# A change to a kernel

A Trainium2 kernel in raw Bass for eight cores. Each change is traced through the code before it is run; then its result is given, and at the end why.

## The inputs

From the reference program:

~~~python
D_MODEL = 2048
BATCH = 4
SEQ = 2048
DEPTH = 1
DEC_BATCH = 128
DEC_SEQ = 8
PAST_LEN = 16384
POOL_WINDOWS = (2, 4, 8, 16)
POOL_MAX = 16
D_POOL = D_MODEL // 2
POOL_GROUP = D_POOL // 4
POOL_OUT_GROUP = D_MODEL // 4
N_HEADS = 8
DK = 128
DV = 256
D_QK = N_HEADS * DK
D_V = N_HEADS * DV
RET_CHUNK = 128
ROPE_BASE = 10000.0
D_FF = 5632
CONV_K = 3
EPS = 1e-6
IN_SPLITS = (D_POOL, D_QK, D_QK, D_V, D_V, D_MODEL, D_MODEL)
N_IN = sum(IN_SPLITS)
def setup_inputs(seed: int = 0) -> dict:
    key = jax.random.key(seed)
    ks = jax.random.split(key, 20)
    f32 = jnp.float32
    nrm = lambda k, s: jax.random.normal(k, s, f32)
    return {
        "x_prompt": nrm(ks[0], (BATCH, SEQ, D_MODEL)),
        "x_sample": nrm(ks[1], (DEC_BATCH, DEC_SEQ, D_MODEL)),
        "state_pool": nrm(ks[2], (DEC_BATCH, POOL_MAX - 1, D_POOL)),
        "state_ret": 0.1 * nrm(ks[3], (DEC_BATCH, N_HEADS, DK, DV)),
        "state_conv": nrm(ks[4], (DEC_BATCH, CONV_K - 1, 2 * D_FF)),
        "g_pre_mix": 1.0 + 0.02 * nrm(ks[5], (D_MODEL,)),
        "w_in": nrm(ks[6], (D_MODEL, N_IN)) * D_MODEL ** -0.5,
        "w_pool": nrm(ks[7], (4, POOL_GROUP, POOL_OUT_GROUP)) * POOL_GROUP ** -0.5,
        "pool_scale": 1.0 + 0.1 * nrm(ks[8], (D_MODEL,)),
        "gn_gain": 1.0 + 0.02 * nrm(ks[9], (D_V,)),
        "w_out": nrm(ks[10], (D_MODEL, D_MODEL)) * D_MODEL ** -0.5,
        "g_post_mix": 1.0 + 0.02 * nrm(ks[11], (D_MODEL,)),
        "g_pre_ffn": 1.0 + 0.02 * nrm(ks[12], (D_MODEL,)),
        "w_up": nrm(ks[13], (D_MODEL, 2 * D_FF)) * D_MODEL ** -0.5,
        "conv_w": nrm(ks[14], (CONV_K, 2 * D_FF)) * CONV_K ** -0.5,
        "conv_b": 0.01 * nrm(ks[15], (2 * D_FF,)),
        "w_down": nrm(ks[16], (D_FF, D_MODEL)) * D_FF ** -0.5,
        "g_post_ffn": 1.0 + 0.02 * nrm(ks[17], (D_MODEL,)),
    }
~~~

## The kernel

This version passes the check below. Parts that the changes do not touch are left out, as marked.

~~~python
from contextlib import ExitStack
import numpy as np
import concourse.bass as bass
import concourse.mybir as mybir
from concourse.bass_utils import run_bass_kernel_spmd
F32 = mybir.dt.float32
BF16 = mybir.dt.bfloat16
AF = mybir.ActivationFunctionType
ALU = mybir.AluOpType
D = 2048
NIN = 11264
DFF = 5632
# ... lines 13 to 15 left out
EPS = 1e-6
NJ = 44
# ... lines 18 to 21 left out
CTX, SMP = 0, 9
LOOP = [9, 0, 1, 2, 3, 4, 5, 6, 7, 8]
NF = 1154
SUB = [(0, 386), (386, 770), (770, 1154)]
# ... lines 26 to 32 left out
    def up(self, key=None, n=1):
        self.count += n
        if key is not None:
            self.value[key] = self.count
        return n
# ... lines 38 to 46 left out
        self.met = {}
    def wait_ge(self, sem, key):
        self.reach(sem, sem.at(key, self.numbering))
    def wait_own(self, sem):
        self.reach(sem, sem.count)
# ... lines 52 to 55 left out
def bc(ap, pos, n):
    dims = [list(d) for d in ap.ap]
    dims.insert(1 + pos, [0, n])
    return bass.AP(ap.tensor, ap.offset, dims)
def cols_of(ti):
    return (0, 2) if ti == CTX else (2 + 128 * (ti - 1), 2 + 128 * ti)
# ... lines 62 to 108 left out
        for c in range(3):
            steps.append(("a", (fc, c)))
        steps.append(("m", fc))
    return steps
# ... lines 113 to 119 stand in the diff
               [[0, 1, 2], [3], [4], [5], [6], [7], [8]]]
def ot_bank(n):
    return 4 if n == 0 else 3 if n >= 8 else 2
def down_slot(i):
    return (i + 10) % 16
def build_program():
    nc = bass.Bass("TRN2", target_bir_lowering=False)
    def din(name, shape):
        return nc.dram_tensor(name, list(shape), F32, kind="ExternalInput").ap()
    def dout(name, shape):
        return nc.dram_tensor(name, list(shape), F32, kind="ExternalOutput").ap()
    xall = din("xall", [2048, D])
    xs = din("xs", [128, D])
    sp_in = din("sp", [4, 120, 2, 256])
    spraw = din("spraw", [16, 15, 1024])
    sr = din("sr", [16, H, DK, DV])
    sc_in = din("sc", [128, 88, 34])
    wk_in = din("wk", [2, 2, 128, 4096])
    wqk_in = din("wqk", [4, 2, 128, 4096])
    wv_in = din("wv", [4, 2, 128, 4096])
    wu_in = din("wu", [4, 128, 4096])
    wg_in = din("wg", [4, 12, 128, 2048])
    wp_in = din("wp", [4, 128, 1024])
# ... lines 143 to 149 stand in the diff
    cs_in = din("cs", [17, 128, 128])
    bands_in = din("bands", [4, 128, 512])
    bandh_in = din("bandh", [4, 120, 256])
    x1d = nc.dram_tensor("x1d", [9, 128, D], F32).ap()
    fgd = nc.dram_tensor("fgd", [9, 128, 1536], F32).ap()
    y_main = dout("y_main", [1024, D])
    y_s = dout("y_s", [128, D])
# ... lines 157 to 162 left out
    with es:
        A = {}
        def place(base, limit, *parts):
            o = base
            for name, nbytes in parts:
                A[name] = o
                o += (nbytes + 31) // 32 * 32
            assert o <= limit, (parts[0][0], o, limit)
            return o
        B_HT, B_MT, B_MISC, B_W, B_F, TOTAL = 0, 40960, 77888, 143936, 209472, 212800
        place(B_HT, B_MT, ("hT", 40960))
        place(B_MT, B_MISC, ("mT", 36928))
        place(B_F, TOTAL, ("tab", 2080), ("identb", 256), ("stat", 512), ("gns", 256))
        place(B_W, B_F, ("QK", 16384), ("Vw", 16384), ("Uw", 8192), ("G", 6 * 4096))
        place(B_W, B_F, ("WO", 65536))
        place(B_MT, B_MISC, ("hT0", 28672))
        place(A["G"], B_F, ("x0", 8192), ("x1", 8192), ("x2", 8192))
        place(B_MISC, B_W, ("t1", 2048), ("t2", 2048), ("cs", 5120), ("htok", 28672), ("kp", 14336), ("cs0", 3584),
              ("xa0", 4096), ("xa1", 4096), ("dt2", 224))
        place(A["htok"], B_W, ("mask0", 2048), ("mask1", 2048), ("u", 5120), ("zT", 4640), ("Rf", 2048), ("Rbf", 1024),
              ("qk0", 1024), ("qk1", 1024), ("qkT0", 1024), ("qkT1", 1024), ("v0", 1024), ("v1", 1024), ("vS", 1024),
              ("STm0", 512), ("STm1", 512), ("kpp0", 512), ("kpp1", 512), ("kS", 512), ("on0", 1024), ("on1", 1024),
# ... lines 185 to 191 stand in the diff
              ("cv1", 4 * NCV), ("cv2", 4 * NCV), ("scT", 88 * 136))
        place(A["ur0"], B_F, ("GD", 8192), ("fs0", 2048), ("fs1", 2048), ("fs2", 2048), ("junk", 1024),
              ("fx0", 8192), ("dx0", 8192), ("fx2", 8192))
        A["fx1"] = A["hT"] + 6 * 4096
        A["dx1"] = A["hT"] + 8 * 4096
        arena = es.enter_context(nc.sbuf_tensor("arena", [128, TOTAL // 4], F32))
        ps = es.enter_context(nc.psum_tensor("ps", [128, 4096], F32))
        def V(name, nbytes, dt=F32, pat=None, boff=0, **kw):
            o = A[name] + boff
            ap = arena[:, o // 4:(o + nbytes) // 4]
            if dt == BF16:
                ap = ap.bitcast(BF16)
            if pat:
                ap = ap.rearrange(pat, **kw)
            return ap
        def PSf(b0, nb=1):
            return ps[:, b0 * 512:(b0 + nb) * 512]
        def PSb(b0, nb=1):
            return ps[:, b0 * 512:(b0 + nb) * 512].bitcast(BF16)
        def PH(half):
            return ps[:, half * 256:(half + 1) * 256]
        def S(name):
            return Sem(es.enter_context(nc.semaphore(name)))
        p_tr, p_k, p_M, p_qk, p_v, p_u, p_R, p_att, p_g, p_out, p_h2, p_up, p_dn = map(S, (
            "p_tr", "p_k", "p_M", "p_qk", "p_v", "p_u", "p_R", "p_att", "p_g", "p_out", "p_h2", "p_up", "p_dn"))
        v_nrm, v_hT, v_rot0, v_M, v_rot, v_st, v_gn, v_uo, v_m, v_b, v_h2, v_cv, v_dn = map(S, (
            "v_nrm", "v_hT", "v_rot0", "v_M", "v_rot", "v_st", "v_gn", "v_uo", "v_m", "v_b", "v_h2", "v_cv", "v_dn"))
        a_nrm, a_M, a_v, a_u, a_kpp, a_T, a_st, a_gn, a_z, a_cast, a_sg, a_b, a_cv, a_gl, a_dn = map(S, (
            "a_nrm", "a_M", "a_v", "a_u", "a_kpp", "a_T", "a_st", "a_gn", "a_z", "a_cast", "a_sg", "a_b", "a_cv",
            "a_gl", "a_dn"))
        d_tab, d_ident, d_cs0, d_cs, d_band, d_wpool, d_u, d_nr, d_np, d_sc0, d_sc, d_nc, d_misc, d_gb = map(S, (
            "d_tab", "d_ident", "d_cs0", "d_cs", "d_band", "d_wpool", "d_u", "d_nr", "d_np", "d_sc0", "d_sc", "d_nc", "d_misc",
            "d_gb"))
        d_x = [S("d_x%d" % i) for i in range(3)]
        d_ht = [S("d_ht%d" % i) for i in range(7)]
        d_wk = [[S("d_wk%d_%d" % (b, h)) for h in range(2)] for b in range(2)]
        d_qk = [S("d_qk%d" % i) for i in range(2)]
        d_v = [S("d_v%d" % i) for i in range(2)]
        d_g = [S("d_g%d" % i) for i in range(6)]
        d_mask = [S("d_mask%d" % i) for i in range(2)]
# ... lines 232 to 237 stand in the diff
        d_up = [S("d_up%d" % i) for i in range(3)]
        d_dn = [S("d_dn%d" % i) for i in range(16)]
        d_fg = [S("d_fg%d" % i) for i in range(3)]
        d_fx = [S("d_fx%d" % i) for i in range(3)]
        d_dx = [S("d_dx%d" % i) for i in range(2)]
        d_y = [S("d_y%d" % i) for i in range(3)]
        every = ([p_tr, p_k, p_M, p_qk, p_v, p_u, p_R, p_att, p_g, p_out, p_h2, p_up, p_dn, v_nrm, v_hT, v_rot0, v_M,
# ... lines 245 to 257 stand in the diff
        psT = tab[:, 48:64]
        rowmask = tab[:, 64:80]
        epsd = tab[:, 80:96].rearrange("p (a h) -> p a h", a=2)
        zeta = tab[:, 96:112].rearrange("p (a h) -> p a h", a=2)
        dtab = tab[:, 112:168].rearrange("p (t h) -> p t h", t=7)
        convtab = tab[:, 168:520].rearrange("p (j c) -> p j c", c=4)
        identb = V("identb", 256, BF16)
        stat = V("stat", 512)
# ... lines 266 to 293 left out
        on = [V("on%d" % i, 1024, BF16) for i in range(2)]
# ... lines 295 to 302 left out
        Rb = [V("Rb", 1024, BF16, "p (h v) -> p h v", boff=1024 * i, h=2) for i in range(4)]
        kppm = [V("kppm", 512, BF16, "p (h n) -> p h n", boff=512 * i, h=2) for i in range(2)]
        sret, sgr, sga = (V(nm, 4 * NF) for nm in ("sret", "sr", "sa"))
        bx = [V("bx%d" % i, 8192) for i in range(2)]
# ... lines 307 to 312 stand in the diff
        cv = [V("cv%d" % i, 4 * NCV) for i in range(3)]
        scT = V("scT", 88 * 136, F32, "p (j c) -> p j c", c=34)
        actT = V("actT", NJ * 2304, BF16, "p (j n) -> p j n", j=NJ)
        DS = [V("hT", 4096, BF16, "p (k n) -> p k n", boff=4096 * i, k=4) for i in range(10)]
# ... lines 317 to 332 left out
        def tensor_program(e, w):
            freed = {}
            def claim(*halves):
                for hf in halves:
                    for dep in freed.get(hf, ()):
                        w.wait_ge(*dep)
            def release(halves, *deps):
                for hf in halves:
                    freed[hf] = deps
            def transpose_x(idx):
                pb = 4 + 2 * (idx % 2)
                src = htok[idx] if idx < 7 else xa[idx % 2]
                if idx < 7:
                    w.wait_ge(d_ht[idx], "all")
# ... lines 347 to 349 left out
                pv = PSb(pb, 2)
                for kc in range(16):
                    ins = e.transpose(out=pv[:, kc * 128:(kc + 1) * 128], in_=src[:, kc * 128:(kc + 1) * 128],
                                      identity=identb)
                ins.then_inc(p_tr.h, p_tr.up(idx))
                release(range(2 * pb, 2 * pb + 4), (v_hT, idx))
            def k_proj(blk, t):
# ... lines 357 to 359 left out
                for kc in range(16):
                    w.wait_ge(d_wk[blk][kc // 8], "all")
# ... lines 362 to 365 left out
            w.wait_ge(d_ident, "all")
# ... lines 367 to 390 left out
            for hp in range(4):
                for step, n in HP_STEPS:
# ... lines 393 to 431 left out
                    elif step == "tr":
                        w.wait_ge(v_rot, (hp, n))
                        claim(6, 7)
                        pv = PH(6).bitcast(BF16).rearrange("p (h n) -> p h n", h=4)
# ... lines 436 to 490 left out
                    elif step == "ot":
# ... lines 492 to 495 left out
                        pv = PH(2 * ob).bitcast(BF16)
                        for c in range(4):
                            ins = e.transpose(out=pv[:, c * 128:(c + 1) * 128], in_=src[:, c * 128:(c + 1) * 128],
                                              identity=identb)
                        ins.then_inc(p_att.h, p_att.up(("ot", hp, n)))
                        release((2 * ob, 2 * ob + 1), (a_T, ("ot", hp, n)))
                    elif step == "sv":
                        w.wait_ge(v_st, ("S", hp, 0))
# ... lines 504 to 526 left out
                    elif step == "g":
# ... lines 528 to 531 left out
                        c0, c1 = SUB[c]
# ... lines 533 to 540 left out
                    elif step == "a":
# ... lines 542 to 544 left out
                        c0, c1 = SUB[c]
                        w.wait_ge(a_z, (hp, 9))
                        w.wait_ge(d_wpool, hp)
                        claim(2 * bank, 2 * bank + 1)
                        for kc in range(2):
                            ins = e.matmul(ps[:, bank * 512:bank * 512 + c1 - c0],
                                           lhsT=wpool[:, kc, fc * 128:(fc + 1) * 128], rhs=zT[:, kc, c0:c1],
# ... lines 552 to 568 stand in the diff
                c0, c1 = cols_of(t)
                order = ([(kc, nb) for kc in range(16) for nb in (2, 3, 0, 1)] if t == 0 else
                         [(kc, nb) for nb in (2, 3, 0, 1) for kc in range(16)])
                for kc, nb in order:
                    w.wait_ge(d_wo[kc], "all")
                    w.wait_ge(v_m, ("m", kc // 4, kc % 4))
                    if kc == 0:
                        claim(2 * (base + nb), 2 * (base + nb) + 1)
                    ins = e.matmul(ps[0:nr, (base + nb) * 512:(base + nb + 1) * 512], lhsT=mT[:, kc, c0:c1],
# ... lines 578 to 590 stand in the diff
                k += 1
# ... lines 592 to 598 stand in the diff
                                   rhs=h2T[:, kc, c0:c1], start=(kc == 0), stop=(kc == 15))
                ins.then_inc(p_up.h, p_up.up((un, c)))
                release((2 * bank, 2 * bank + 1), (a_cv, (un, c)))
            k = 0
            for nb, groups in enumerate(DOWN_GROUPS):
                for gi, tiles in enumerate(groups):
                    banks = [(k + i) % 8 for i in range(len(tiles))]
                    k += len(tiles)
                    for kc in range(NJ):
                        pc = 11 * nb + kc // 4
                        w.wait_ge(d_dn[down_slot(pc)], pc)
# ... lines 610 to 623 left out
        def scalar_program(e, w):
            def norm(idx):
# ... lines 626 to 630 left out
                e.activation(out=dst, in_=xf[idx % 3], func=AF.Square, scale=RD,
                             accum_out=stat[:, 2 * idx:2 * idx + 1]).then_inc(a_nrm.h, a_nrm.up())
                w.wait_own(a_nrm)
                e.activation(out=stat[:, 2 * idx + 1:2 * idx + 2], in_=stat[:, 2 * idx:2 * idx + 1], func=AF.Sqrt,
                             scale=1.0, bias=EPS).then_inc(a_nrm.h, a_nrm.up(("sd", idx)))
                w.wait_ge(v_nrm, idx)
                w.wait_own(a_nrm)
                e.activation(out=dst, in_=xf[idx % 3], func=AF.Copy, scale=stat[:, 2 * idx + 1:2 * idx + 2]).then_inc(
                    a_nrm.h, a_nrm.up(("h", idx)))
            w.wait_ge(d_tab, "all")
            for t in range(7):
                w.wait_ge(d_ht[t], "all")
                w.wait_own(a_nrm)
                e.activation(out=xa[0], in_=htok[t], func=AF.Square, scale=RD,
                             accum_out=stat[:, 2 * t:2 * t + 1]).then_inc(a_nrm.h, a_nrm.up(("ss", t)))
            for idx in range(7, 11):
                norm(idx)
            for fc in range(16):
                w.wait_ge(p_M, (fc, 0))
                e.activation(out=Mall[:, 0:2, fc * 256:(fc + 1) * 256],
                             in_=PSf(2 * (fc % 2)).rearrange("p (q n) -> p q n", q=2), func=AF.Copy,
                             scale=gT[:, 0, fc:fc + 1]).then_inc(a_M.h, a_M.up(fc))
                if fc in TA_AFTER_M and TA_AFTER_M[fc] + 2 < 10:
                    norm(9 + TA_AFTER_M[fc])
            def deviation(hp, n):
                b = gns[n % 2]
                w.wait_ge(v_gn, ("var", hp, n))
                e.activation(out=b[:, 16:18], in_=b[:, 16:18], func=AF.Sqrt, scale=1.0, bias=0.0).then_inc(
                    a_gn.h, a_gn.up(("sd", hp, n)))
            def normalise(hp, n, half):
# ... lines 661 to 663 left out
                for h in range(2):
                    e.activation(out=dst[:, h * 256:(h + 1) * 256], in_=PH(half + h), func=AF.Identity,
                                 scale=b[:, 16 + h:17 + h], bias=b[:, 18 + h:19 + h]).then_inc(
                        a_gn.h, a_gn.up((hp, n)))
            for hp in range(4):
                for step, n in HP_STEPS:
# ... lines 670 to 679 left out
                    elif step == "tr":
                        w.wait_ge(v_rot, (hp, n))
                        dst = kS if n == 0 else kpp[n % 2]
                        for h in range(2):
                            e.activation(out=dst[:, h, :], in_=qk[n % 2][:, 2 + h, :], func=AF.Copy,
                                         scale=zeta[:, is_smp(n), 2 * hp + h:2 * hp + h + 1]).then_inc(
# ... lines 686 to 698 left out
                    elif step == "z":
                        w.wait_ge(p_att, ("z", hp, n))
                        c0, c1 = cols_of(ti)
                        e.copy(out=zT[:, :, c0:c1], in_=PH(6).rearrange("p (c n) -> p c n", c=2)[:, :, 0:c1 - c0]
                               ).then_inc(a_z.h, a_z.up((hp, n)))
                    elif step == "ot":
                        w.wait_ge(p_att, ("ot", hp, n))
                        c0, c1 = cols_of(ti)
                        pv = PH(2 * ot_bank(n)).bitcast(BF16).rearrange("p (c n) -> p c n", c=4)
                        e.copy(out=mT[:, 4 * hp:4 * hp + 4, c0:c1], in_=pv[:, :, 128 - (c1 - c0):128]).then_inc(
# ... lines 709 to 714 left out
                    elif step == "g":
                        fc, wh, c = n
                        c0, c1 = SUB[c]
# ... lines 718 to 727 left out
                        e.activation(out=(sret, sgr, sga)[wh][:, c0:c1],
                                     in_=ps[:, bank * 512:bank * 512 + c1 - c0], func=AF.Sigmoid).then_inc(
                            a_sg.h, a_sg.up((hp, fc, wh, c)))
            for t in range(10):
                nr = 2 if t == CTX else 128
                base = 4 * (t % 2)
                sa, sb = stat[0:nr, 40 + 4 * t:41 + 4 * t], stat[0:nr, 42 + 4 * t:43 + 4 * t]
                w.wait_ge(p_out, t)
                if t == 0:
# ... lines 737 to 744 stand in the diff
                w.wait_own(a_b)
                e.activation(out=stat[0:nr, 41 + 4 * t:42 + 4 * t], in_=sa, func=AF.Sqrt, scale=1.0, bias=EPS).then_inc(
                    a_b.h, a_b.up(("sd", t)))
                w.wait_ge(v_b, ("x1", t))
                w.wait_own(a_b)
                e.activation(out=bb[t % 2][0:nr, :], in_=bx[t % 2][0:nr, :], func=AF.Square, scale=RD,
                             accum_out=sb).then_inc(a_b.h, a_b.up())
# ... lines 752 to 769 stand in the diff
                k += 1
                c0, c1 = SUB[c]
                jidx = j + NJ * hf
                w2, bb_ = convtab[:, jidx, 2:3], convtab[:, jidx, 3:4]
                pb = ps[:, bank * 512:(bank + 1) * 512]
# ... lines 775 to 781 left out
                if c == 0:
                    e.copy(out=uu[:, 0:386], in_=pb[:, 0:386]).then_inc(a_cv.h, a_cv.up())
                    e.activation(out=cc[:, 0:384], in_=pb[:, 2:386], func=AF.Identity, scale=w2, bias=bb_).then_inc(
                        a_cv.h, a_cv.up((un, c)))
                elif c == 1:
                    e.copy(out=uu[:, 386:770], in_=pb[:, 0:384]).then_inc(a_cv.h, a_cv.up())
                    e.activation(out=cc[:, 384:768], in_=pb[:, 0:384], func=AF.Identity, scale=w2, bias=bb_).then_inc(
                        a_cv.h, a_cv.up((un, c)))
                else:
                    e.copy(out=uu[:, 770:1026], in_=pb[:, 0:256]).then_inc(a_cv.h, a_cv.up())
                    e.copy(out=uu[:, 1026:1186].rearrange("p (s c) -> p s c", s=16)[:, :, 2:10],
                           in_=pb[:, 256:384].rearrange("p (s c) -> p s c", s=16)).then_inc(a_cv.h, a_cv.up("smp"))
                    e.activation(out=cc[:, 768:1024], in_=pb[:, 0:256], func=AF.Identity, scale=w2, bias=bb_).then_inc(
# ... lines 795 to 797 left out
                    e.activation(out=cc[:, 1024:1184], in_=uu[:, 1026:1186], func=AF.Identity, scale=w2,
                                 bias=bb_).then_inc(a_cv.h, a_cv.up(("all", un)))
# ... lines 800 to 802 left out
            for nb, groups in enumerate(DOWN_GROUPS):
                k0 = sum(len(g) for gs in DOWN_GROUPS[:nb] for g in gs)
                for t in range(9):
# ... lines 806 to 812 left out
                    e.activation(out=junk, in_=PSf(bank), func=AF.Square, scale=RD,
                                 accum_out=stat[:, 80 + 4 * t + nb:81 + 4 * t + nb]).then_inc(
# ... lines 815 to 826 left out
        def vector_program(e, w):
# ... lines 828 to 831 left out
            def evict_x(idx):
                pb = 4 + 2 * (idx % 2)
                c0 = (idx if idx < 7 else LOOP[idx - 7]) * 128
                w.wait_ge(p_tr, idx)
                e.tensor_tensor(out=(hT0 if idx < 7 else hT)[:, :, c0:c0 + 128],
                                in0=PSb(pb, 2).rearrange("p (k n) -> p k n", k=16), in1=bc(gT[:, 0, :], 1, 128),
                                op=ALU.mult).then_inc(v_hT.h, v_hT.up(idx))
            def turn(src, cs, sem):
                w.wait_own(sem)
                e.tensor_tensor(out=V("t1", 2048, F32, "p (g d) -> p g d", g=8),
                                in0=src.rearrange("p (g d) -> p g d", g=8), in1=bc(cs[:, 0:64], 0, 8),
                                op=ALU.mult).then_inc(sem.h, sem.up())
# ... lines 844 to 925 left out
            for hp in range(4):
                for step, n in HP_STEPS:
# ... lines 928 to 955 left out
                    elif step == "sc":
                        w.wait_ge(p_att, ("sc", hp, n))
                        w.wait_ge(d_mask[hp % 2], hp)
                        e.tensor_tensor(out=STm[n % 2], in0=PH(6).rearrange("p (h n) -> p h n", h=2),
                                        in1=mask[hp % 2][:, is_smp(n)], op=ALU.mult).then_inc(
                            v_st.h, v_st.up(("S", hp, n)))
                    elif step == "o":
# ... lines 963 to 966 left out
                        for h in range(2):
                            e.scalar_tensor_tensor(out=Rf[:, h, :], in0=Rf[:, h, :], scalar=GC_P[2 * hp + h],
                                                   in1=PH(12 + h), op0=ALU.mult, op1=ALU.add).then_inc(
                                v_st.h, v_st.up(("R", hp, n)))
                        scales(hp, n)
                    elif step == "cast":
# ... lines 973 to 977 left out
                        e.tensor_scalar(out=kppm[n % 2], in0=kS, scalar1=rowmask[:, n:n + 1], scalar2=None,
                                        op0=ALU.mult).then_inc(v_st.h, v_st.up(("km", hp, n)))
# ... lines 980 to 989 left out
                    elif step == "g" and n[1] == 0:
                        fc, wh, c = n
                        c0, c1 = SUB[c]
                        bank = (0, 1, 2, 7)[gate_no(fc, wh, c) % 4]
                        w.wait_ge(a_sg, (hp, fc, 0, c))
                        e.tensor_tensor(out=sret[:, c0:c1], in0=sret[:, c0:c1],
                                        in1=ps[:, bank * 512:bank * 512 + c1 - c0], op=ALU.mult).then_inc(
                            v_m.h, v_m.up(("t", hp, fc, c)))
                    elif step == "m1":
# ... lines 999 to 1001 left out
                        e.scalar_tensor_tensor(out=sret, in0=mT[:, ch, :], scalar=gnT[:, ch:ch + 1], in1=sret,
                                               op0=ALU.mult, op1=ALU.mult).then_inc(v_m.h, v_m.up())
                        w.wait_ge(a_sg, (hp, n, 1, 2))
                        w.wait_own(v_m)
                        e.tensor_tensor(out=sret, in0=sret, in1=sgr, op=ALU.mult).then_inc(v_m.h, v_m.up())
                    elif step == "a":
                        fc, c = n
                        c0, c1 = SUB[c]
# ... lines 1010 to 1013 left out
                        e.scalar_tensor_tensor(out=sga[:, c0:c1], in0=ps[:, bank * 512:bank * 512 + c1 - c0],
                                               scalar=psT[:, ch:ch + 1], in1=sga[:, c0:c1], op0=ALU.mult,
                                               op1=ALU.mult).then_inc(v_m.h, v_m.up(("a", hp, fc, c)))
                    elif step == "m":
                        ch = 4 * hp + n
# ... lines 1019 to 1031 stand in the diff
            w.wait_own(v_rot)
            w.wait_ge(d_np, "all")
            w.wait_ge(d_nr, 3)
            for t in range(10):
# ... lines 1036 to 1043 stand in the diff
                e.tensor_tensor(out=yg[0:nr, :], in0=ps[0:nr, base * 512:base * 512 + 2048], in1=GB[0:nr, :],
                                op=ALU.mult).then_inc(v_b.h, v_b.up(("yg", t)))
                w.wait_ge(a_b, ("sd", t))
                e.reciprocal(out=stat[0:nr, c + 1:c + 2], in_=stat[0:nr, c + 1:c + 2]).then_inc(v_b.h, v_b.up())
                w.wait_own(v_b)
                w.wait_ge(d_bx[t % 2], t)
                e.scalar_tensor_tensor(out=bx[t % 2][0:nr, :], in0=yg[0:nr, :], scalar=stat[0:nr, c + 1:c + 2],
                                       in1=bx[t % 2][0:nr, :], op0=ALU.mult, op1=ALU.add).then_inc(
# ... lines 1052 to 1058 stand in the diff
                e.tensor_copy(out=ur[un % 3][:, 1026:1186].rearrange("p (s c) -> p s c", s=16)[:, :, 0:2],
                              in_=scT[:, jidx, 0:32].rearrange("p (s c) -> p s c", s=16)).then_inc(
                    v_cv.h, v_cv.up(("h", un)))
            def conv(un):
                jidx = un // 2 + NJ * (un % 2)
                uu, cc = ur[un % 3], cv[un % 3]
                w.wait_ge(a_cv, ("all", un))
                e.scalar_tensor_tensor(out=cc, in0=uu[:, 1:1185], scalar=convtab[:, jidx, 1:2], in1=cc, op0=ALU.mult,
                                       op1=ALU.add).then_inc(v_cv.h, v_cv.up())
                w.wait_own(v_cv)
                e.scalar_tensor_tensor(out=cc, in0=uu[:, 0:1184], scalar=convtab[:, jidx, 0:1], in1=cc, op0=ALU.mult,
# ... lines 1070 to 1076 left out
            def act(j):
                w.wait_ge(a_gl, j)
                gg, vv = cv[(2 * j + 1) % 3], cv[(2 * j) % 3]
                if j == 16:
                    w.wait_ge(d_x1[0], 8)
                    w.wait_ge(d_x1[1], 9)
                w.wait_ge(v_cv, ("c", 2 * j))
                e.tensor_tensor(out=actT[:, j, 0:1024], in0=gg[:, 0:1024], in1=vv[:, 0:1024], op=ALU.mult).then_inc(
                    v_cv.h, v_cv.up())
                e.tensor_tensor(out=actT[:, j, 1024:1152].rearrange("p (s c) -> p s c", s=16),
# ... lines 1087 to 1093 stand in the diff
                history(un)
            w.wait_ge(d_sc, "all")
            for un in range(2 * NJ):
# ... lines 1097 to 1100 left out
            w.wait_ge(d_gb, "ffn")
            k = 0
            for nb, groups in enumerate(DOWN_GROUPS):
                for t in range(9):
                    bank = k % 8
                    w.wait_ge(a_dn, (nb, t))
                    if nb < 3:
                        if k >= 3:
                            w.wait_ge(d_fg[k % 3], k - 3)
                        e.tensor_tensor(out=fs[k % 3], in0=PSf(bank), in1=GD[:, nb * 512:(nb + 1) * 512],
                                        op=ALU.mult).then_inc(v_dn.h, v_dn.up(("fg", nb, t)))
# ... lines 1112 to 1115 left out
                    if t >= 3:
                        w.wait_ge(d_y[t % 3], t - 3)
                    w.wait_ge(d_fx[t % 3], t)
                    e.tensor_tensor(out=f[:, 1536:2048], in0=PSf(bank), in1=GD[:, 1536:2048], op=ALU.mult).then_inc(
# ... lines 1120 to 1127 left out
                    e.reciprocal(out=stat[:, c + 2:c + 3], in_=stat[:, c + 2:c + 3]).then_inc(v_dn.h, v_dn.up())
                    w.wait_own(v_dn)
                    w.wait_ge(d_dx[t % 2], t)
                    for q in range(2):
                        cs_ = slice(1024 * q, 1024 * (q + 1))
                        e.scalar_tensor_tensor(out=f[:, cs_], in0=f[:, cs_], scalar=stat[:, c + 2:c + 3],
                                               in1=dx[t % 2][:, cs_], op0=ALU.mult, op1=ALU.add).then_inc(
                            v_dn.h, v_dn.up(("y", t, q)))
        def gpsimd_program(e, w):
# ... lines 1137 to 1153 left out
            def load_wo(kc):
# ... lines 1155 to 1162 left out
                e.dma_start(out=WO[:, kc, :], in_=wo_in[kc]).then_inc(d_wo[kc].h, d_wo[kc].up("all", 16))
            e.dma_start(out=identb, in_=ident_in).then_inc(d_ident.h, d_ident.up("all", 16))
# ... lines 1165 to 1212 left out
            def load_up(j):
                if j < 2:
                    w.wait_ge(v_m, ("m", 3, 3))
                    e.dma_start(out=flat(UT[j]), in_=wup_in[j]).then_inc(d_ut[j].h, d_ut[j].up(j, 16))
# ... lines 1217 to 1237 left out
        def sync_program(e, w):
# ... lines 1239 to 1242 left out
            e.dma_start(out=tab, in_=tab_in).then_inc(d_tab.h, d_tab.up("all", 16))
            e.dma_start(out=cs0, in_=cs_in[0:7].rearrange("t p c -> p t c")).then_inc(d_cs0.h, d_cs0.up("all", 16))
# ... lines 1245 to 1247 left out
            w.wait_ge(d_ht[3], "all")
            for idx in range(7, 17):
                load_x(idx)
            e.dma_start(out=np_s[:, 0:7, :], in_=spraw[:, 8:15, :]).then_inc(d_misc.h, d_misc.up("all", 16))
# ... lines 1252 to 1261 left out
            for hp in range(4):
                if hp < 3:
                    if hp > 0:
                        w.wait_ge(v_st, ("S", hp - 1, 9))
# ... lines 1266 to 1282 left out
                w.wait_ge(v_st, ("R", hp, 9))
                e.dma_start(out=nr_p[2 * hp:2 * hp + 2].rearrange("h d v -> d h v"), in_=Rf).then_inc(
                    d_nr.h, d_nr.up(hp, 16))
            d_np.value["all"] = d_np.count
# ... lines 1287 to 1293 stand in the diff
                    d_bx[t % 2].h, d_bx[t % 2].up(t, 16))
            w.wait_ge(v_m, ("m", 3, 3))
            w.wait_ge(d_np, "all")
            w.wait_ge(d_nr, 3)
# ... lines 1298 to 1307 stand in the diff
            for j0 in (0, NJ):
                e.dma_start(out=scT[:, j0:j0 + 2], in_=sc_in[:, j0:j0 + 2]).then_inc(d_sc0.h, d_sc0.up("all", 16))
            for j0 in (0, NJ):
                e.dma_start(out=scT[:, j0 + 2:j0 + NJ], in_=sc_in[:, j0 + 2:j0 + NJ]).then_inc(
                    d_sc.h, d_sc.up("all", 16))
            w.wait_ge(v_cv, ("act", NJ - 1))
            e.dma_start(out=GD, in_=gvec[1].partition_broadcast(128)).then_inc(d_gb.h, d_gb.up("ffn", 16))
            e.dma_start(out=nc_o, in_=scT).then_inc(d_nc.h, d_nc.up("all", 16))
            def load_dx(t):
                if t >= 2:
                    w.wait_ge(v_dn, ("y", t - 2, 1))
                else:
                    w.wait_ge(d_nc, "all") if t == 0 else w.wait_ge(p_dn, ("pc", 31))
                w.wait_ge(d_x1[(t + 1) % 2], t + 1)
                e.dma_start(out=dx[t % 2], in_=x1d[t]).then_inc(d_dx[t % 2].h, d_dx[t % 2].up(t, 16))
            def load_fx(t):
                if t >= 3:
                    w.wait_ge(d_y[t % 3], t - 3)
                elif t > 0:
                    w.wait_ge(p_dn, ("pc", 31)) if t == 1 else w.wait_ge(d_nc, "all")
                w.wait_ge(d_fg[t % 3], 18 + t)
                e.dma_start(out=fx[t % 3][:, 0:1536], in_=fgd[t]).then_inc(d_fx[t % 3].h, d_fx[t % 3].up(t, 16))
# ... lines 1330 to 1343 left out
            for sem in [d_misc, d_np, d_nr, d_nc] + d_sto + d_y:
# ... lines 1345 to 1368 left out
def _tables():
# ... lines 1370 to 1373 left out
    epsd = np.stack([EPS * g[None, :] ** (-2.0 * (r[:, None] + 1)), EPS * g[None, :] ** (-2.0 * (i8[:, None] + 1))],
                    axis=1)
    zeta = np.stack([DK ** -0.5 * g[None, :] ** (127.0 - r[:, None]), DK ** -0.5 * g[None, :] ** (7.0 - i8[:, None])],
                    axis=1)
# ... lines 1378 to 1411 left out
    return np.concatenate([np.cos(ang), np.sin(ang)], axis=1).astype(np.float32)
def _rows_by_partition(w):
    return w.reshape(16, 128, w.shape[1]).transpose(1, 0, 2)
def kernel(x_prompt, x_sample, state_pool, state_ret, state_conv,
           g_pre_mix, w_in, w_pool, pool_scale, gn_gain, w_out, g_post_mix,
           g_pre_ffn, w_up, conv_w, conv_b, w_down, g_post_ffn, _cores=None):
    f32 = np.float32
    A_ = lambda a: np.ascontiguousarray(np.asarray(a, dtype=f32))
# ... lines 1420 to 1436 left out
    wg = np.stack([A_(w[:, :, 512 * p + 128 * fc:512 * p + 128 * fc + 128]).reshape(128, 2048)
                   for p in range(4) for fc in range(4) for w in (wr_, wg_, wa_)]).reshape(4, 12, 128, 2048)
    wp = np.ascontiguousarray(w_pool.reshape(4, 2, 128, 512).transpose(0, 2, 1, 3)).reshape(4, 128, 1024)
    wo = w_out.reshape(16, 128, D)
    wup_ = _rows_by_partition(w_up)
    wup = np.stack([np.concatenate([wup_[:, :, 128 * j:128 * j + 128], wup_[:, :, DFF + 128 * j:DFF + 128 * j + 128]],
                                   axis=2).reshape(128, 4096) for j in range(NJ)])
    wdn = np.ascontiguousarray(w_down.reshape(11, 4, 128, 4, 512).transpose(3, 0, 2, 1, 4)).reshape(4, 11, 128, 2048)
    consts, masks = _tables()
    col16 = lambda a: A_(a).reshape(16, 128).T
    cw = A_(conv_w).reshape(3, 88, 128)
    cb_ = A_(conv_b).reshape(1, 88, 128)
# ... lines 1449 to 1455 stand in the diff
    band_cache = {}
    for c in cores:
        b, half = c // 2, c % 2
# ... lines 1459 to 1461 left out
        else:
            xall = np.concatenate([np.zeros((1024, D), f32), x_prompt[b, :1024]], axis=0)
            pos_all = np.arange(2048) - 1024
        pos_all = np.maximum(pos_all, 0)
        cs = np.stack([_cs_table(pos_all[t * 128:(t + 1) * 128]) for t in range(16)]
                      + [_cs_table(16384 + (np.arange(128) % 8))], axis=0)
# ... lines 1468 to 1507 left out
~~~

## The check

Each version is built for the chip and then run in the instruction-level simulator with its race detector on. The run must end, and the outputs must be finite and agree with the reference within bounds. A version can fail by a data race, a semaphore race, a deadlock, NaN or inf, wrong values, a read of memory that it has not written, or a refusal by the build. The simulator fills memory that was never written with NaN and refuses most reads of bytes that still belong to an earlier tile.

## Change 1, to the kernel above

~~~diff
--- before.py
+++ after.py
@@ -113,7 +113,7 @@
 HP_STEPS = hp_steps()
 TA_AFTER_K = {4: 0, 6: 1}
 TA_AFTER_M = {1: 2, 3: 3, 5: 4, 7: 5, 9: 6, 11: 7, 13: 8, 14: 9}
-UNITS = [(0, 0), (0, 1), (1, 0), (1, 1), (2, 0), "h2", (2, 1), (0, 2), (1, 2), (2, 2)]
+UNITS = [(0, 0), (0, 1), (1, 0), (1, 1), (2, 0), (2, 1), (0, 2), (1, 2), (2, 2)]
 UNITS += [(u, c) for u in range(3, 2 * NJ) for c in range(3)]
 UP_BANKS = [0, 1, 2, 3, 6, 7, 4, 5]
 DOWN_GROUPS = [[[0, 1, 2, 3, 4], [5, 6, 7, 8]], [[0, 1, 2], [3, 4, 5], [6, 7, 8]], [[0, 1, 2], [3, 4, 5], [6, 7, 8]],
@@ -143,7 +143,7 @@
     wo_in = din("wo", [16, 128, 2048])
     wup_in = din("wup", [NJ, 128, 4096])
     wdn_in = din("wdn", [4, 11, 128, 2048])
-    gvec = din("gvec", [2, D])
+    gvec = din("gvec", [3, D])
     tab_in = din("tab", [128, 520])
     ident_in = din("ident", [128, 128])
     mask_in = din("masks", [4, 128, 512])
@@ -185,7 +185,7 @@
               ("uo", 1024), ("bands", 2560), ("wpool", 2048), ("qTm", 8192), ("st", 8192), ("Rb", 4096),
               ("kppm", 1024), ("spare", 544))
         place(A["st"], B_W, ("sret", 4 * NF), ("sr", 4 * NF), ("sa", 4 * NF))
-        place(B_MISC, B_W, ("bx0", 8192), ("bx1", 8192), ("yg", 8192), ("bb0", 4096), ("bb1", 4096), ("GB", 8192))
+        place(B_MISC, B_W, ("bx0", 8192), ("bx1", 8192), ("yg", 8192), ("bb0", 4096), ("bb1", 4096), ("GB", 8192), ("GF", 8192))
         place(B_W - 16384, B_W, ("UT", 16384))
         place(B_MT, B_W, ("actT", NJ * 2304))
         place(B_W, B_F, ("UP", 24576), ("ur0", 4 * ROW), ("ur1", 4 * ROW), ("ur2", 4 * ROW), ("cv0", 4 * NCV),
@@ -232,6 +232,7 @@
         d_st = [S("d_st%d" % i) for i in range(4)]
         d_sto = [S("d_sto%d" % i) for i in range(4)]
         d_wo = [S("d_wo%d" % i) for i in range(16)]
+        d_h2 = [S("d_h2%d" % i) for i in range(10)]
         d_bx = [S("d_bx%d" % i) for i in range(2)]
         d_x1 = [S("d_x1%d" % i) for i in range(2)]
         d_ut = [S("d_ut%d" % i) for i in range(2)]
@@ -245,13 +246,13 @@
                   v_rot, v_st, v_gn, v_uo, v_m, v_b, v_h2, v_cv, v_dn, a_nrm, a_M, a_v, a_u, a_kpp, a_T, a_st, a_gn,
                   a_z, a_cast, a_sg, a_b, a_cv, a_gl, a_dn, d_tab, d_ident, d_cs0, d_cs, d_band, d_wpool, d_u, d_nr,
                   d_np, d_sc0, d_sc, d_nc, d_misc, d_gb] + d_x + d_ht + d_wk[0] + d_wk[1] + d_qk + d_v + d_g + d_mask + d_st + d_sto
-                 + d_wo + d_bx + d_x1 + d_ut + d_up + d_dn + d_fg + d_fx + d_dx + d_y)
+                 + d_wo + d_h2 + d_bx + d_x1 + d_ut + d_up + d_dn + d_fg + d_fx + d_dx + d_y)
         hT = V("hT", 40960, BF16, "p (k n) -> p k n", k=16)
         hT0 = V("hT0", 28672, BF16, "p (k n) -> p k n", k=16)
         mT = V("mT", 36928, BF16, "p (k n) -> p k n", k=16)
         Mw = [V("mT", 8192, BF16, "p (k n) -> p k n", boff=9232 * i, k=16) for i in range(4)]
         Mall = V("mT", 36928, BF16, "p (q n) -> p q n", q=4)
-        h2T = V("hT", 36928, BF16, "p (k n) -> p k n", k=16)
+        h2T = V("hT", 37376, BF16, "p (k n) -> p k n", k=16)[:, :, 14:1168]
         tab = V("tab", 2080)
         gT = tab[:, 0:32].rearrange("p (a k) -> p a k", a=2)
         gnT = tab[:, 32:48]
@@ -307,6 +308,7 @@
         yg = V("yg", 8192)
         bb = [V("bb%d" % i, 4096, BF16) for i in range(2)]
         GB = V("GB", 8192)
+        GF = V("GF", 8192)
         UT = [V("UT", 8192, BF16, "p (k n) -> p k n", boff=8192 * i, k=16) for i in range(2)]
         UP = [V("UP", 8192, BF16, "p (k n) -> p k n", boff=8192 * i, k=16) for i in range(3)]
         ur = [V("ur%d" % i, 4 * ROW) for i in range(3)]
@@ -552,17 +554,15 @@
                                            start=(kc == 0), stop=(kc == 1))
                         ins.then_inc(p_g.h, p_g.up((hp, fc, 3, c)))
                         release((2 * bank, 2 * bank + 1), (v_m, ("a", hp, fc, c)))
-            def transpose_h2(t):
-                pb = 4 * (t % 2)
-                nr = 2 if t == CTX else 128
-                w.wait_ge(a_b, ("xb", t))
-                claim(*range(2 * pb, 2 * pb + 4))
-                pv = PSb(pb, 2)
+            def transpose_ctx():
+                w.wait_ge(v_b, ("xb", CTX))
+                claim(0, 1, 2, 3)
+                pv = PSb(0, 2)
                 for kc in range(16):
-                    ins = e.transpose(out=pv[:, kc * 128:kc * 128 + nr], in_=bb[t % 2][0:nr, kc * 128:(kc + 1) * 128],
-                                      identity=identb[0:nr, 0:nr])
-                ins.then_inc(p_h2.h, p_h2.up(t))
-                release(range(2 * pb, 2 * pb + 4), (v_h2, t))
+                    ins = e.transpose(out=pv[:, kc * 128:kc * 128 + 2], in_=bb[0][0:2, kc * 128:(kc + 1) * 128],
+                                      identity=identb[0:2, 0:2])
+                ins.then_inc(p_h2.h, p_h2.up("ctx"))
+                release((0, 1, 2, 3), (v_h2, "ctx"))
             for t in range(10):
                 base = 4 * (t % 2)
                 nr = 2 if t == CTX else 128
@@ -578,13 +578,10 @@
                                    rhs=WO[:, kc, nb * 512:(nb + 1) * 512], start=(kc == 0), stop=(kc == 15))
                 ins.then_inc(p_out.h, p_out.up(t))
                 release(range(2 * base, 2 * base + 8), (v_b, ("yg", t)))
-                if t > 0:
-                    transpose_h2(t - 1)
+                if t == 1:
+                    transpose_ctx()
             k = 0
             for item in UNITS:
-                if item == "h2":
-                    transpose_h2(9)
-                    continue
                 un, c = item
                 j, hf = un // 2, un % 2
                 bank = UP_BANKS[k % 8]
@@ -592,7 +589,9 @@
                 c0, c1 = SUB[c]
                 wb = UT[j] if j < 2 else UP[(j - 2) % 3]
                 w.wait_ge(d_ut[j] if j < 2 else d_up[(j - 2) % 3], j)
-                w.wait_ge(v_h2, (3, 6, 9)[c])
+                w.wait_ge(v_h2, "ctx")
+                for t in range(3 * c + 1, 3 * c + 4):
+                    w.wait_ge(d_h2[t], "all")
                 claim(2 * bank, 2 * bank + 1)
                 for kc in range(16):
                     ins = e.matmul(ps[:, bank * 512:bank * 512 + c1 - c0], lhsT=wb[:, kc, hf * 128:(hf + 1) * 128],
@@ -737,8 +736,10 @@
                     w.wait_ge(v_m, ("m", 3, 3))
                     w.wait_ge(d_np, "all")
                     w.wait_ge(d_nr, 3)
-                if t >= 2:
-                    w.wait_ge(p_h2, t - 2)
+                if t == 2:
+                    w.wait_ge(p_h2, "ctx")
+                if t > 2:
+                    w.wait_ge(d_h2[t - 2], "all")
                 w.wait_own(a_b)
                 e.activation(out=bb[t % 2][0:nr, :], in_=ps[0:nr, base * 512:base * 512 + 2048], func=AF.Square,
                              scale=RD, accum_out=sa).then_inc(a_b.h, a_b.up(("ss", t)))
@@ -752,18 +753,12 @@
                 w.wait_own(a_b)
                 e.activation(out=stat[0:nr, 43 + 4 * t:44 + 4 * t], in_=sb, func=AF.Sqrt, scale=1.0, bias=EPS).then_inc(
                     a_b.h, a_b.up(("sd2", t)))
-                w.wait_ge(v_b, ("rs2", t))
-                w.wait_own(a_b)
-                e.activation(out=bb[t % 2][0:nr, :], in_=bx[t % 2][0:nr, :], func=AF.Copy,
-                             scale=stat[0:nr, 43 + 4 * t:44 + 4 * t]).then_inc(a_b.h, a_b.up(("xb", t)))
             def gelu(j):
                 w.wait_ge(v_cv, ("c", 2 * j + 1))
                 e.activation(out=cv[(2 * j + 1) % 3], in_=cv[(2 * j + 1) % 3], func=AF.Gelu_apprx_tanh).then_inc(
                     a_gl.h, a_gl.up(j))
             k = 0
             for item in UNITS:
-                if item == "h2":
-                    continue
                 un, c = item
                 j, hf = un // 2, un % 2
                 bank = UP_BANKS[k % 8]
@@ -1019,13 +1014,10 @@
                         w.wait_own(v_m)
                         e.tensor_tensor(out=mT[:, ch, :], in0=sret, in1=sga, op=ALU.add).then_inc(
                             v_m.h, v_m.up(("m", hp, n)))
-            def evict_h2(t):
-                pb = 4 * (t % 2)
-                nr = 2 if t == CTX else 128
-                c0, c1 = cols_of(t)
-                w.wait_ge(p_h2, t)
-                e.tensor_tensor(out=h2T[:, :, c0:c1], in0=PSb(pb, 2).rearrange("p (k n) -> p k n", k=16)[:, :, 0:nr],
-                                in1=bc(gT[:, 1, :], 1, nr), op=ALU.mult).then_inc(v_h2.h, v_h2.up(t))
+            def evict_ctx():
+                w.wait_ge(p_h2, "ctx")
+                e.tensor_copy(out=h2T[:, :, 0:2], in_=PSb(0, 2).rearrange("p (k n) -> p k n", k=16)[:, :, 0:2]).then_inc(
+                    v_h2.h, v_h2.up("ctx"))
             w.wait_own(v_m)
             w.wait_own(v_gn)
             w.wait_own(v_st)
@@ -1036,8 +1028,8 @@
                 nr = 2 if t == CTX else 128
                 base = 4 * (t % 2)
                 c = 40 + 4 * t
-                if t > 0:
-                    evict_h2(t - 1)
+                if t == 1:
+                    evict_ctx()
                 w.wait_ge(a_b, ("ss", t))
                 w.wait_ge(d_gb, "mix")
                 w.wait_own(v_b)
@@ -1052,7 +1044,12 @@
                     v_b.h, v_b.up(("x1", t)))
                 w.wait_ge(a_b, ("sd2", t))
                 e.reciprocal(out=stat[0:nr, c + 3:c + 4], in_=stat[0:nr, c + 3:c + 4]).then_inc(
-                    v_b.h, v_b.up(("rs2", t)))
+                    v_b.h, v_b.up())
+                w.wait_own(v_b)
+                w.wait_ge(d_gb, "ff0")
+                e.scalar_tensor_tensor(out=bb[t % 2][0:nr, :], in0=bx[t % 2][0:nr, :], scalar=stat[0:nr, c + 3:c + 4],
+                                       in1=GF[0:nr, :], op0=ALU.mult, op1=ALU.mult).then_inc(
+                    v_b.h, v_b.up(("xb", t)))
             def history(un):
                 jidx = un // 2 + NJ * (un % 2)
                 w.wait_own(v_cv)
@@ -1087,7 +1084,6 @@
                                 in0=gg[:, 1024:1184].rearrange("p (s c) -> p s c", s=16)[:, :, 2:10],
                                 in1=vv[:, 1024:1184].rearrange("p (s c) -> p s c", s=16)[:, :, 2:10],
                                 op=ALU.mult).then_inc(v_cv.h, v_cv.up(("act", j)))
-            evict_h2(9)
             w.wait_own(v_b)
             w.wait_ge(d_sc0, "all")
             for un in range(3):
@@ -1287,7 +1283,7 @@
             def load_bx(t):
                 nr = 2 if t == CTX else 128
                 if t >= 2:
-                    w.wait_ge(a_b, ("xb", t - 2))
+                    w.wait_ge(v_b, ("xb", t - 2))
                     if t >= 3:
                         w.wait_ge(d_x1[t % 2], t - 2)
                 e.dma_start(out=bx[t % 2][0:nr, :], in_=xsrc(t)[128 - nr:128, :]).then_inc(
@@ -1298,10 +1294,15 @@
             load_bx(0)
             e.dma_start(out=GB, in_=gvec[0].partition_broadcast(128)).then_inc(d_gb.h, d_gb.up("mix", 16))
             load_bx(1)
+            e.dma_start(out=GF, in_=gvec[2].partition_broadcast(128)).then_inc(d_gb.h, d_gb.up("ff0", 16))
             for t in range(10):
                 if t > 0:
                     w.wait_ge(v_b, ("x1", t))
                     e.dma_start(out=x1d[t - 1], in_=bx[t % 2]).then_inc(d_x1[t % 2].h, d_x1[t % 2].up(t, 16))
+                    w.wait_ge(v_b, ("xb", t))
+                    c0, c1 = cols_of(t)
+                    e.dma_start_transpose(out=h2T[:, :, c0:c1], in_=bb[t % 2]).then_inc(
+                        d_h2[t].h, d_h2[t].up("all", 16))
                 if t + 2 < 10:
                     load_bx(t + 2)
             w.wait_ge(p_out, 9)
@@ -1449,7 +1450,7 @@
     convtab = np.concatenate([cw, cb_], axis=0).transpose(2, 1, 0).reshape(128, 352)
     tab = np.ascontiguousarray(np.concatenate(
         [col16(g_pre_mix), col16(g_pre_ffn), col16(gn_gain), col16(pool_scale), consts, convtab], axis=1))
-    gvec = np.stack([A_(g_post_mix), A_(g_post_ffn)], axis=0)
+    gvec = np.stack([A_(g_post_mix), A_(g_post_ffn), A_(g_pre_ffn)], axis=0)
     ident = np.eye(128, dtype=f32)
     cores = list(range(NCORES)) if _cores is None else list(_cores)
     in_maps = []
~~~

### Trace

1. Hunks in order.
   - `UNITS` loses `"h2"`.
   - `gvec` grows to `[3, D]`, and the host stacks `g_pre_ffn` as row 2.
   - `place` adds `GF`, 8192 bytes.
   - `d_h2`, ten semaphores, is created and listed in `every`.
   - `h2T` becomes a 1168-column view sliced `[:, :, 14:1168]`.
   - Tensor: `transpose_h2` becomes `transpose_ctx`, on banks 0 and 1, semaphore `p_h2` "ctx". The up matmuls wait on `v_h2` "ctx" and `d_h2[t]`.
   - Scalar: waits before the `bb` write change, and the Copy that made `xb` goes.
   - Vector: `evict_ctx` replaces `evict_h2`. A `scalar_tensor_tensor` writes `bb` using `GF`, and `("xb", t)` moves to `v_b`.
   - Sync: `load_bx` waits on `v_b`. `GF` is loaded on `d_gb` "ff0", and `dma_start_transpose` writes `h2T`.

2. Space for `GF`. The placed sum is 8192·3 + 4096·2 + 8192·2 = 49152 bytes from `B_MISC` = 77888, ending at 127040. `UT` begins at 143936 − 16384 = 127552. The 512 bytes between them remain free, so `GF` and `UT` are disjoint.

3. Does `GF` land on bytes still in use? It covers `B_MISC` + 40960 to 49152. From `htok` at +9216, the printed parts put `wpool` at about +41504 and `qTm` at about +43552, so both are beneath it. `sret` begins near +51744, above it. The readers of those two are PE matmuls, and the sync engine passes `w.wait_ge(v_m, ("m", 3, 3))` before this load. The "m" step for (3, 3) consumes the "a" products, which follow the earlier PE work in program order, and PE matmuls complete in that order. The old readers are finished.

4. `h2T` layout. The pitch is 1168·2 = 2336 bytes = 73·32, and 16 rows make 37376, within `hT`'s 40960. Tile 1 starts at `cols_of(1)` = (2, 130), which is raw column 16, or byte 32. Tile 9 starts at column 1026+14 = 1040, byte 2080 = 65·32. Every destination is 32-byte aligned in every row. The data is 2-byte, there are 128 source partitions, the destination is SBUF, and the issuer is SP, as the Trainium skill's DMA page asks of a hardware transpose. All printed transposing DMAs are issued from this one sync queue, so no two transposing streams coincide. How the builder folds a [128, 2048] source into a [128, 16, 128] output is not printed; nothing printed refuses it.

5. Is `bb` ordered? At t=0, vector waits `a_b ("sd2", 0)`, which follows both Squares, then writes `bb[0]` rows 0 and 1 and posts `xb 0`. PE transposes after `w.wait_ge(v_b, ("xb", CTX))`. At t=2 scalar waits `p_h2` "ctx" before writing `bb[0]`; at t=3 it waits `d_h2[1]`; at t=9 it waits `d_h2[7]`. Each is the previous reader of the same buffer, so reuse is closed.

6. Does removing the scalar Copy free `bx` too early? `load_bx(t)` now waits `v_b ("xb", t-2)`. That instruction comes after `a_b sd2`, hence after scalar's Square on `bx`, and is itself the last compute reader. For t ≥ 3 the store is covered by `d_x1[t % 2], t - 2`. For t=2 no store of tile 0 exists. The overwrite is ordered.

7. PSUM for `transpose_ctx`. PE issues it after tile 1's matmuls (banks 4–7). `claim(0, 1, 2, 3)` waits on `v_b ("yg", 0)`, which itself waits on scalar's `ss 0`. The release makes tile 2 wait on `v_h2` "ctx" for halves 0–3; halves 4–7 keep `yg 0`. Vector's `evict_ctx` runs at the top of t=1 and needs only `xb 0` and PE's tile-1 work, both already able to proceed. No cycle appears. For units, `k` was never advanced by `"h2"`, so the banks are unchanged; banks 0–3 wait on `yg 8` and banks 4–7 on `yg 9`.

8. `h2T` reads. SUB 0 covers columns 0–386 = ctx plus tiles 1–3, and the loop `range(1, 4)` waits on exactly those. SUB 2 waits on tiles 7–9. Each `d_h2[t]` carries one DMA and reaches only 16. `actT` later overwrites `bb` and `GF`, but `act(0)` follows a gelu that needs all three sub-blocks of units 0 and 1, hence all transposes; vector itself finished reading `GF`.

9. Vector operands. `reciprocal` is followed by `w.wait_own(v_b)` before the `scalar_tensor_tensor` reads the scalar, so that same-engine dependency is held. The two tensor inputs both start at partition 0. Scale placement is right: `GF` is indexed by column, matching row-major `bb`, and `gT[:, 1, :]` no longer multiplies at eviction.

10. `d_gb`. Before the change, one load was outstanding when vector waited for "mix". Now sync issues
    `e.dma_start(out=GB, ...)...d_gb.up("mix", 16)`, then `load_bx(1)`, then
    `e.dma_start(out=GF, ...)...d_gb.up("ff0", 16)`.
    The values are mix = 16 and ff0 = 32. Does anything make the second issue wait for the first's completion? `load_bx(1)` has t < 2, so it contains no wait. The `GF` line has none in front of it. Both DMAs are in flight on one semaphore.

11. At t=0 vector executes `w.wait_ge(d_gb, "mix")`, that is ≥ 16, then reads `GB[0:nr, :]`. A DMA's 16 comes as increments from separate engines, and on HWDGE 16−k of them are posted at once. The Trainium skill's DMA page warns that with two in-flight DMAs sharing a semaphore the threshold can be passed before the earlier one has landed; queue order gives no completion order. For example, 10 increments from `GB` plus 6 from `GF` satisfy 16 while part of `GB` is absent. Does another wait cover `GB`? Before the `yg` read there are `a_b ("ss", t)`, `d_gb` "mix" and `wait_own(v_b)`; none names the `GB` transfer otherwise. `d_bx` comes later. So the suspicion holds.

12. The "ff0" wait at 32 is the total of both loads, so it is sound; "ffn" at 48 is issued after `act(NJ - 1)`, far later. Only "mix" is ambiguous.

13. Weighing: buffers, banks, alignment and progress close on printed lines. The ambiguous "mix" wait exists on every schedule, because both increments are issued without a wait between them, and it is met at tile 0. The stale read of `GB` is its consequence. The forecast is that the race detector reports a wait on `d_gb` that increments from either DMA can meet.

Verdict before the run: it fails with a semaphore race (chance of passing: 6 in 100).

### Result

The version failed with a semaphore race.

~~~text
SemaphoreRace: DVE (I-18996) waits for semaphore $154 d_gb >= 16, which can be met by SP (I-20779) (incremented it to 16) and also by SP (I-20781) (incremented it to 32): on hardware the wait may pass after either.
~~~

## Trying a fix

Steps 10 and 11 found this fault. In the message, I-18996 is the vector wait for "mix"; SP I-20781 raises `d_gb` to 32, so it is the `GF` load. A repair must order that load after the `GB` increments; one sync wait does so without another semaphore.

~~~diff
--- before.py
+++ after.py
@@ -1295,4 +1295,5 @@
             e.dma_start(out=GB, in_=gvec[0].partition_broadcast(128)).then_inc(d_gb.h, d_gb.up("mix", 16))
             load_bx(1)
+            w.wait_ge(d_gb, "mix")
             e.dma_start(out=GF, in_=gvec[2].partition_broadcast(128)).then_inc(d_gb.h, d_gb.up("ff0", 16))
             for t in range(10):
~~~

Sync issues `GF` only after all 16 increments of `GB`, so none of its own can meet "mix". The new wait cannot deadlock: the `GB` load is already issued and needs no compute engine. The later "ffn" load waits for `v_cv`, which vector posts after "ff0". No space or semaphore is added. What remains is a fault the race hid, chiefly how `dma_start_transpose` folds its source into `h2T`. Chance of passing: 80 in 100.

The patched version passed the check.

The run confirms that ordering the `GF` load after `GB` clears the race, and that the transpose and layout pass the check; the patched version was not run on a chip. The patch cures the fault and keeps the whole change, giving up the overlap of the two loads. "A repair must order that load" is too strong: a semaphore of its own for `GF` would do too. No other printed load needs mending.

## Why change 1 failed

The deciding rule is from the Trainium skill's DMA page: a DMA's count comes from engines that finish independently, so two DMAs in flight on one semaphore can reach 16 before the first has landed. A chip is exposed too: vector could multiply by stale `GB` bytes (not run). Before the change, `w.wait_ge(v_cv, ("act", NJ - 1))` kept the "ffn" load far behind the "mix" wait.

The trace in hindsight. The forecast was right, and steps 10 and 11 decided it.

Step 2's 512 bytes are free only in the phase in which `GF` and `UT` are in use: `actT`, from `B_MT` = 40960, spans 44·2304 = 101376 bytes to 142336 and covers that gap later.

Step 3 is incomplete: `GF` also overlaps the tail of `bands`, which ends at +41504, and part of the earlier `kp`, and the lines that read `qTm` are left out. The patched version keeps the same layout and the same transpose and passed the check, which settles this and the doubt in step 4 as far as the check goes.

To carry over, as a rule: when a load is added to a semaphore that already counts another DMA, and a wait takes the earlier count and not the total, check that the earlier load has landed, or the earlier wait has been passed, before the new load is issued; otherwise the new load's increments can meet the earlier threshold.
